# A change to a kernel

A Trainium2 kernel in raw Bass for eight cores. Each change is traced through the code before it is run; then its result is given, and at the end why.

## The inputs

From the reference program:

~~~python
D_MODEL = 1024
BATCH = 8
SEQ = 4096
DEPTH = 1
MLSTM_HEADS = 4
MLSTM_DIM = D_MODEL
MLSTM_HEAD_DIM = MLSTM_DIM // MLSTM_HEADS
MLSTM_CHUNK = 64
CONV_WIDTH = 3
SGU_DIM = D_MODEL
SGU_GROUPS = 8
SGU_GROUP_DIM = SGU_DIM // SGU_GROUPS
SGU_CHUNK = 128
FF_DIM = 4 * D_MODEL
N_BRANCH = 2
N_GATE_ROWS = 4
F_BIAS_LO = 3.0
F_BIAS_HI = 6.0
EPS = 1e-6
IN_SIZES = (2 * MLSTM_DIM, MLSTM_DIM, MLSTM_DIM, SGU_DIM, SGU_DIM, N_BRANCH * D_MODEL, N_GATE_ROWS * MLSTM_HEADS)
D_IN = 2 * MLSTM_DIM + MLSTM_DIM + MLSTM_DIM + SGU_DIM + SGU_DIM + N_BRANCH * D_MODEL + N_GATE_ROWS * MLSTM_HEADS
kernel_name = 'hybrid_mlstm_sgu_block'
def setup_inputs(seed: int = 0) -> dict:
    key = jax.random.key(seed)
    ks = jax.random.split(key, 20)
    D = D_MODEL
    H = MLSTM_HEADS
    nrm = jax.random.normal
    f32 = jnp.float32
    x = nrm(ks[0], (BATCH, SEQ, D), f32)
    c = nrm(ks[1], (BATCH, D), f32)
    w_ada = nrm(ks[2], (DEPTH, D, 6 * D), f32) * (0.5 * D ** -0.5)
    b_ada = 0.01 * nrm(ks[3], (DEPTH, 6 * D), f32)
    norm1_g = 1.0 + 0.01 * nrm(ks[4], (DEPTH, D), f32)
    norm2_g = 1.0 + 0.01 * nrm(ks[5], (DEPTH, D), f32)
    w_in = nrm(ks[6], (DEPTH, D, D_IN), f32) * D ** -0.5
    f_lin = jnp.linspace(F_BIAS_LO, F_BIAS_HI, H, dtype=f32)
    zeros_h = jnp.zeros((H,), f32)
    b_if = jnp.stack([zeros_h, f_lin, zeros_h, f_lin])[None] + 0.1 * nrm(ks[7], (DEPTH, N_GATE_ROWS, H), f32)
    conv_w = nrm(ks[8], (DEPTH, CONV_WIDTH, 2 * MLSTM_DIM), f32) * CONV_WIDTH ** -0.5
    conv_b = 0.01 * nrm(ks[9], (DEPTH, 2 * MLSTM_DIM), f32)
    mh_g = 1.0 + 0.01 * nrm(ks[10], (DEPTH, MLSTM_DIM), f32)
    ln_v_g = 1.0 + 0.01 * nrm(ks[11], (DEPTH, SGU_DIM), f32)
    ln_v_b = 0.01 * nrm(ks[12], (DEPTH, SGU_DIM), f32)
    w_s = nrm(ks[13], (DEPTH, SGU_GROUPS, SGU_CHUNK, SGU_CHUNK), f32) * SGU_CHUNK ** -0.5
    b_s = 1.0 + 0.1 * nrm(ks[14], (DEPTH, SGU_GROUPS, SGU_CHUNK), f32)
    w_out = nrm(ks[15], (DEPTH, D, D), f32) * D ** -0.5
    w1 = nrm(ks[16], (DEPTH, D, FF_DIM), f32) * D ** -0.5
    w2 = nrm(ks[17], (DEPTH, FF_DIM, D), f32) * FF_DIM ** -0.5
    normf_g = 1.0 + 0.01 * nrm(ks[18], (D,), f32)
    return {'x': x, 'c': c, 'w_ada': w_ada, 'b_ada': b_ada, 'norm1_g': norm1_g, 'norm2_g': norm2_g,
            'w_in': w_in, 'b_if': b_if, 'conv_w': conv_w, 'conv_b': conv_b, 'mh_g': mh_g,
            'ln_v_g': ln_v_g, 'ln_v_b': ln_v_b, 'w_s': w_s, 'b_s': b_s, 'w_out': w_out,
            'w1': w1, 'w2': w2, 'normf_g': normf_g}
~~~

## The kernel

This version passes the check below. Parts that the changes do not touch are left out, as marked.

~~~python
import numpy as np
import ml_dtypes
from contextlib import ExitStack
import concourse.bass as bass
import concourse.mybir as mybir
from concourse.bass_utils import run_bass_kernel_spmd
F32 = mybir.dt.float32
BF16 = mybir.dt.bfloat16
ALU = mybir.AluOpType
AF = mybir.ActivationFunctionType
D = 1024
S = 4096
NT = 32
DIN = 8208
EPS = 1e-6
ARENA_WORDS = 52992
ENGS = ["pe", "act", "dve", "pool", "sp"]
class Res:
    __slots__ = ("name", "lw", "rd")
    def __init__(self, name):
        self.name = name
        self.lw = None
        self.rd = []
class DSem:
    __slots__ = ("handle", "n", "last")
    def __init__(self, handle):
        self.handle = handle
        self.n = 0
        self.last = None
# ... lines 30 to 32 left out
SYNC_LAT = 0.35
class Sched:
    def __init__(self):
        self.all = []
        self.res = {}
        self.seg = 0
        self.by_rank = {0}
        self.lead = 0
        self.consts = []
    def R(self, *key):
        r = self.res.get(key)
        if r is None:
            r = Res(key)
            self.res[key] = r
        return r
# ... lines 48 to 69 left out
        def add(d, is_soft=False):
            if d is not None and d.seg == o.seg:
                deps[d.gid] = d
                (soft if is_soft else hard).add(d.gid)
# ... lines 74 to 110 left out
    def alias(self, old, new):
        prev = []
        for key in old:
            r = self.R(*key)
            prev += ([r.lw] if r.lw is not None else []) + r.rd
        prev = list({o.gid: o for o in prev}.values())
        for key in new:
            r = self.R(*key)
            assert r.lw is None, key
            r.rd = list({o.gid: o for o in r.rd + prev}.values())
    def barrier(self):
        self.seg += 1
# ... lines 123 to 228 left out
def build_program(debug=False):
    nc = bass.Bass("TRN2", target_bir_lowering=False)
    SCH = Sched()
    R = SCH.R
    def din(name, shape, dt=F32):
        return nc.dram_tensor(name, list(shape), dt, kind="ExternalInput").ap()
# ... lines 235 to 254 left out
    identb = din("identb", [128, 128], BF16)
    out = nc.dram_tensor("out", [S, D], F32, kind="ExternalOutput").ap()
    sk = "ExternalOutput" if debug else "Internal"
    mod_d = nc.dram_tensor("mod_d", [6 * D], F32, kind=sk).ap()
    mix_d = nc.dram_tensor("mix_d", [S, D], BF16, kind=sk).ap()
    hf_d = [nc.dram_tensor(f"hf{j}_d", [S, 256], F32, kind=sk).ap() for j in range(2)]
    wq_d = [nc.dram_tensor(f"wq{j}_d", [128, 8, 768], BF16, kind=sk).ap() for j in range(4)]
    wg_d = [nc.dram_tensor(f"wg{j}_d", [128, 8, 512], BF16, kind=sk).ap() for j in range(4)]
    mixa_d = nc.dram_tensor("mixa_d", [S, D], BF16, kind=sk).ap()
    w1_d = nc.dram_tensor("w1_d", [8, 128, 8, 512], BF16, kind=sk).ap()
    w2_d = nc.dram_tensor("w2_d", [8, 128, 4, 1024], BF16, kind=sk).ap()
    wo_d = nc.dram_tensor("wo_d", [2, 128, 8, 512], BF16, kind=sk).ap()
    es = ExitStack()
    with es:
        arena = es.enter_context(nc.sbuf_tensor("arena", [128, ARENA_WORDS], F32))
        ps_all = es.enter_context(nc.psum_tensor("ps", [128, 4096], F32))[:, :]
        banks = [ps_all[:, i * 512:(i + 1) * 512] for i in range(8)]
        esem = {e: es.enter_context(nc.semaphore(f"sem_{e}")) for e in ENGS}
        nsem = [0]
        def new_dsem():
            nsem[0] += 1
            return DSem(es.enter_context(nc.semaphore(f"dsem{nsem[0]}")))
        ptr = [0]
        regions = []
        def alloc(shape, dt=F32, res=(), at=None):
            n = 1
            for s_ in shape[1:]:
                n *= s_
            nb = (n * (4 if dt == F32 else 2) + 31) // 32 * 32
            if at is None:
                off = ptr[0]
                ptr[0] += nb
            else:
                off = at
            assert off + nb <= ARENA_WORDS * 4, ("arena overflow", off + nb)
            keys = [k if isinstance(k, tuple) else (k,) for k in res]
            old = []
            for r in regions:
                if r[0] < off + nb and off < r[1]:
                    assert r[2] and keys, ("no owner", shape, r)
                    old += r[2]
            regions.append((off, off + nb, keys))
            if old:
                SCH.alias(old, keys)
            ap = arena[:, off // 4:(off + nb) // 4]
            if dt != F32:
                ap = ap.bitcast(dt)
            ap = ap[:, 0:n]
            if len(shape) == 3:
                ap = ap.rearrange("p (a b) -> p a b", a=shape[1], b=shape[2])
            return ap
        def bank_bf(i):
            return banks[i][:, :].bitcast(BF16)
        def PB(i):
            return R("bank", i)
        def nfree(ap):
            n = 1
            for s_ in ap.shape[1:]:
                n *= s_
            return n
        def E(eng, fn, reads=(), writes=(), occ=0.3):
            return SCH.op(eng, fn, reads, writes, occ=occ)
        def DMA(q, o_ap, i_ap, reads, writes, sem, pace=(), **kw):
            if q == "pool" and sem is None:
                sem = new_dsem()
            nbytes = nfree(o_ap) * o_ap.shape[0] * (4 if o_ap.dtype == F32 else 2)
            return SCH.op(q, lambda e, o_ap=o_ap, i_ap=i_ap, kw=kw: e.dma_start(out=o_ap, in_=i_ap, **kw),
                          reads, writes, dsem=sem, pace=pace, occ=0.4 if q == "sp" else 0.9, lat=3.0 + nbytes / (280e3 if q == 'sp' else 100e3))
        def MMG(items, reads, writes, share=1):
            def fn(e, items=items):
                ins = None
                for (o_, l_, r_, st, sp) in items:
                    ins = e.matmul(o_, l_, r_, start=st, stop=sp)
                return ins
            t = 0.0
            for (o_, l_, r_, st, sp) in items:
                t += max(64, nfree(r_)) * 0.000417 * (4 if l_.dtype == F32 else 1) + 0.0025
            t /= share
            return SCH.op("pe", fn, reads, writes, occ=t, lat=t + 0.15)
        def TRG(items, reads, writes):
            def fn(e, items=items):
                ins = None
                for (o_, i_) in items:
                    ins = e.transpose(o_, i_, ident)
                return ins
            t = 0.065 * len(items)
            return SCH.op("pe", fn, reads, writes, occ=t, lat=t + 0.15)
        def ACTF(o_, i_, func, reads, writes, eng="act", **kw):
            t = 0.17 + nfree(o_) * 0.000833 + (0.19 if "accum_out" in kw else 0.0)
            t += 0.093 * sum(not isinstance(kw.get(n_, 1.0), float) for n_ in ("scale", "bias"))
            return SCH.op("act", lambda e, o_=o_, i_=i_, func=func, kw=kw: e.activation(o_, i_, func, **kw),
                          reads, writes, occ=t)
        def vcost(eng, o_):
            if eng == "dve":
                return 0.16 if nfree(o_) < 16 else 0.18 + nfree(o_) * 0.00104
            return 0.15 + nfree(o_) * 0.0022
        def TS(eng, o_, i_, s1, s2, op0, op1, reads, writes):
            t = vcost(eng, o_) if eng == "dve" else 0.2 + nfree(o_) * 0.0012
            if op1 is None:
                return E(eng, lambda e, o_=o_, i_=i_: e.tensor_scalar(o_, i_, s1, None, op0), reads, writes, t)
            return E(eng, lambda e, o_=o_, i_=i_: e.tensor_scalar(o_, i_, s1, s2, op0, op1), reads, writes, t)
        def TT(eng, o_, a_, b_, op, reads, writes):
            return E(eng, lambda e, o_=o_, a_=a_, b_=b_, op=op: e.tensor_tensor(o_, a_, b_, op), reads, writes,
                     0.6 if op == ALU.pow else vcost(eng, o_))
        def STT(o_, a_, sc, b_, op0, op1, reads, writes):
            return E("dve", lambda e, o_=o_, a_=a_, sc=sc, b_=b_, op0=op0, op1=op1:
                     e.scalar_tensor_tensor(o_, a_, sc, b_, op0, op1), reads, writes, vcost("dve", o_))
        def RSTD(ve_ap, out_ap, r_in, r_out):
            return TT("pool", out_ap, ve_ap, neghalf[:, 0:1], ALU.pow, [r_in, RC], [r_out])
        RC = R("consts")
# ... lines 365 to 379 left out
        cws = alloc([128, 48], res=[("const", 5), "consts"])
# ... lines 381 to 384 left out
        def load_const(n):
            DMA("sp", consts[n][0], consts[n][1], [], [R("const", n)], new_dsem())
# ... lines 387 to 392 left out
        hT4 = hT.rearrange("p (b k n) -> p b k n", b=8, k=8)
        def hTt(kc, i):
            return hT4[:, i // 4, kc, (i % 4) * 128:(i % 4 + 1) * 128]
        base_persist = ptr[0]
        def RH(i):
            return R("hT", i)
        def RMOD(n):
            return [R("mod_d", n + m, j) for m in range(2) for j in range(4)]
# ... lines 401 to 415 left out
        G = alloc([128, 32, 16], F32, ["gates"])
# ... lines 417 to 421 left out
        NXB = 3
# ... lines 423 to 434 left out
        def load_x(i):
            DMA("sp", xb[i % NXB], x[i * 128:(i + 1) * 128, :], [], [R("xb", i % NXB)], xsem[i % NXB])
        load_const(0)
        for kc in range(8):
            DMA("sp", wad[kc], w_ada[kc * 128:(kc + 1) * 128, 0:2048], [], [R("wad", kc)], wasem[kc])
        load_const(1)
        for j in range(4):
            DMA("sp", bada[32 * j:32 * j + 1, :], b_ada[0:1, j * 512:(j + 1) * 512], [], [R("bada", j)], new_dsem())
        load_x(0)
        DMA("sp", n1s, n1gb, [], [R("lgs")], new_dsem())
        load_const(2)
        ACTF(cact, cB, AF.Silu, [R("const", 0)], [R("cact")])
        for kc in range(8):
            MMG([(banks[0][32 * j:32 * j + 1, 0:512], cact[:, kc:kc + 1], wad[kc][:, j * 512:(j + 1) * 512], kc == 0, kc == 7)
                 for j in range(4)], [R("cact"), R("wad", kc)], [PB(0)], share=3)
        for kc in range(8):
            DMA("sp", wad[kc], w_in[kc * 128:(kc + 1) * 128, 4096:6144], [], [R("wad", kc)], wasem[kc])
# ... lines 452 to 463 left out
        DMA("sp", lgs, lngb, [R("B1b"), R("A1b"), R("wad", 3)], [R("lgs")], new_dsem())
        DMA("sp", lbs, lnbb, [], [R("lbs")], new_dsem())
        def cast_uv(kc):
            for m in range(2):
                o_ = wsgu4[:, 2 * m:2 * m + 2, kc, :]
                i_ = wad[kc][:, m * 1024:(m + 1) * 1024].rearrange("p (g n) -> p g n", g=2)
                w_ = [R("wsgu", 2 * m, kc), R("wsgu", 2 * m + 1, kc)]
                if m == 0:
                    ACTF(o_, i_, AF.Copy, [R("wad", kc)], w_)
                else:
                    E("dve", lambda e, o_=o_, i_=i_: e.tensor_copy(o_, i_), [R("wad", kc)], w_, 0.75)
        def load_m(n):
            DMA("sp", wad[n].rearrange("p (k n) -> p k n", k=2), w_in[n * 256:(n + 1) * 256, 7168:8192].rearrange("(kc p) n -> p kc n", p=128),
                [], [R("wad", n)], wasem[n])
        def cast_m(n):
            for j in range(2):
                kc = 2 * n + j
                o_ = wsgu4[:, 4:6, kc, :]
                i_ = wad[n][:, j * 1024:(j + 1) * 1024].rearrange("p (g n) -> p g n", g=2)
                w_ = [R("wsgu", 4, kc), R("wsgu", 5, kc)]
                if j == 0:
                    ACTF(o_, i_, AF.Copy, [R("wad", n)], w_)
                else:
                    E("dve", lambda e, o_=o_, i_=i_: e.tensor_copy(o_, i_), [R("wad", n)], w_, 0.75)
        def norm1_a(i):
            k3 = i % NXB
            ACTF(junk, xb[k3], AF.Square, [R("xb", k3)], [R("junk"), R("ss", i)], accum_out=ss[:, i:i + 1])
            TS("dve", ss[:, 32 + i:33 + i], ss[:, i:i + 1], 1.0 / D, EPS, ALU.mult, ALU.add, [R("ss", i)], [R("ve", i)])
            RSTD(ss[:, 32 + i:33 + i], ss[:, i:i + 1], R("ve", i), R("rs", i))
        def norm1_b(i):
            k3, k2 = i % NXB, i % 2
            e = "dve" if i == 0 else "pool"
            ACTF(xb[k3], xb[k3], AF.Copy, [R("xb", k3), R("rs", i)], [R("xb", k3)], scale=ss[:, i:i + 1])
            TT(e, xb[k3], xb[k3], A1b, ALU.mult, [R("xb", k3), R("A1b")], [R("xb", k3)])
            TT(e, xh[k2], xb[k3], B1b, ALU.add, [R("xb", k3), R("B1b")], [R("xh", k2)])
        def norm1_t(i):
            k2 = i % 2
            TRG([(bank_bf(7)[:, kc * 128:(kc + 1) * 128], xh[k2][:, kc * 128:(kc + 1) * 128]) for kc in range(8)],
                [R("xh", k2), RC], [PB(7)])
            ACTF(hT4[:, i // 4, :, (i % 4) * 128:(i % 4 + 1) * 128], bank_bf(7).rearrange("p (a b) -> p a b", a=8, b=128), AF.Copy,
                 [PB(7)], [RH(i)])
        norm1_a(0)
        norm1_a(1)
        norm1_b(0)
        norm1_t(0)
        for kc in range(8):
# ... lines 510 to 522 left out
        SCH.alias([("wad", 6), ("wad", 7)], [("wst",)])
        mxb_sem = [new_dsem() for _ in range(2)]
        TS("dve", wss, wss, 0.5, None, ALU.mult, None, [R("wss")], [R("wss")])
        TS("dve", bh, bss, 0.5, None, ALU.mult, None, [RC], [R("bh")])
        head_casts = []
        for kind, h in (("q", 0), ("g", 0), ("q", 1), ("q", 2), ("g", 1), ("q", 3), ("g", 2), ("g", 3)):
            gs_ = new_dsem()
            for j in range(3 if kind == "q" else 2):
                for m in range(4):
                    head_casts.append((kind, h, j, m, gs_))
        def cast_next(after):
            if not head_casts:
                return False
            kind, h, j, m, gs_ = head_casts.pop(0)
            if kind == "q":
                dst, c0, rr = wq_d[h][:, 2 * m:2 * m + 2, j * 256:(j + 1) * 256], (0, 1024, 2048)[j] + h * 256, R("wq_d", h, j, m)
            else:
                dst, c0, rr = wg_d[h][:, 2 * m:2 * m + 2, j * 256:(j + 1) * 256], (3072, 6144)[j] + h * 256, R("wg_d", h, j, m)
            DMA("pool", dst, w_in[m * 256:(m + 1) * 256, c0:c0 + 256].rearrange("(kc p) n -> p kc n", p=128), [], [rr], gs_, pace=after)
            return True
        wst_sem = new_dsem()
        b2sem = [new_dsem() for _ in range(4)]
        rowsem = [new_dsem() for _ in range(4)]
        def mod_load(n):
            c0 = 2048 + n * 512
            DMA("sp", wst, w_ada[:, c0:c0 + 512].rearrange("(kc p) n -> p kc n", p=128), [R("ss", 3 + 3 * n)], [R("wst")], wst_sem)
            for j in range(4):
                DMA("sp", bada[32 * j:32 * j + 1, 0:128], b_ada[0:1, c0 + j * 128:c0 + (j + 1) * 128], [], [R("bada", j)], b2sem[j])
        def mod_part(n):
            c0 = 2048 + n * 512
            MMG([(banks[6][32 * j:32 * j + 1, 0:128], cact[:, kc:kc + 1], wst[:, kc, j * 128:(j + 1) * 128], kc == 0, kc == 7)
                 for kc in range(8) for j in range(4)], [R("cact"), R("wst")], [PB(6)], share=3)
            for j in range(4):
                pr = slice(32 * j, 32 * j + 1)
                TT("dve", row[pr, 0:128], banks[6][pr, 0:128], bada[pr, 0:128], ALU.add,
                   [PB(6), R("bada", j)], [R("row", j)])
                DMA("sp", mod_d[c0 + j * 128:c0 + (j + 1) * 128].rearrange("(o n) -> o n", o=1), row[pr, 0:128],
                    [R("row", j)], [R("mod_d", n, j)], rowsem[j])
        def RM(i):
            return R("mix_d", i)
        RG = R("gates")
        def p2_proj(i, gs=(2, 3, 0, 1, 4, 5)):
            for g in gs:
                MMG([(banks[g][:, 0:512], hTt(kc, i), wsgu4[:, g, kc, :],
                      kc == 0, kc == 7) for kc in range(8)], [RH(i)] + [R("wsgu", g, kc) for kc in range(8)], [PB(g)])
        def p2_gates(i):
            MMG([(banks[6][:, 0:16], hTt(kc, i), wg[:, kc, :], kc == 0, kc == 7)
                 for kc in range(8)], [RH(i), R("wg")], [PB(6)])
            TT("dve", G[:, i, :], banks[6][:, 0:16], bifs[:, i * 16:(i + 1) * 16], ALU.add, [PB(6), RC], [RG])
        for kc in range(8):
# ... lines 573 to 625 left out
            DMA("sp", mix_d[i * 128:(i + 1) * 128, :], vn[k], [R("vn", k)], [RM(i)], mxb_sem[k])
        ptr[0] = base_a
        gsc = {nm: alloc([128, 128], F32, [("gsc", nm)]) for nm in ["uF", "sF", "uB", "sB"]}
        wvi = alloc([128, 256], F32, ["wvi"])
        base_heads = ptr[0]
        SPf = alloc([128, 128], F32, ["SPf"], at=base_persist)
        SPb = alloc([128, 128], F32, ["SPb"], at=base_persist + 512)
        tmpe = alloc([128, 128], F32, ["tmpe"], at=base_persist + 1024)
        for (SPx, c0, key) in [(SPf, 4, "SPf"), (SPb, 12, "SPb")]:
            ACTF(tmpe.rearrange("p (a b) -> p a b", a=32, b=4), G[:, :, c0:c0 + 4], AF.Exp, [RG], [R("tmpe")], scale=-1.0)
            ACTF(SPx, tmpe, AF.Ln, [R("tmpe")], [R(key)], bias=1.0)
        MMG([(banks[1][:, 0:128], maskF, SPf, True, True)], [R("SPf"), RC], [PB(1)])
        MMG([(banks[1][:, 128:256], maskB, SPb, True, True)], [R("SPb"), RC], [PB(1)])
        MMG([(banks[1][:, 256:384], ones, SPf, True, True)], [R("SPf"), RC], [PB(1)])
        MMG([(banks[1][:, 384:512], ones, SPb, True, True)], [R("SPb"), RC], [PB(1)])
        for nm, c0 in (("sF", 256), ("sB", 384)):
            ACTF(gsc[nm], banks[1][:, c0:c0 + 128], AF.Exp, [PB(1)], [R("gsc", nm)], scale=-1.0)
        for nm, c0, g0 in (("uF", 0, 0), ("uB", 128, 8)):
            TT("dve", tmpe.rearrange("p (a b) -> p a b", a=32, b=4), banks[1][:, c0:c0 + 128].rearrange("p (a b) -> p a b", a=32, b=4),
               G[:, :, g0:g0 + 4], ALU.add, [PB(1), RG], [R("tmpe")])
            ACTF(gsc[nm], tmpe, AF.Exp, [R("tmpe")], [R("gsc", nm)])
        for ci, nm in enumerate(["F", "B"]):
            ACTF(wvi[:, ci * 128:(ci + 1) * 128], banks[1][:, ci * 128:(ci + 1) * 128], AF.Exp, [PB(1)], [R("wvi")])
        for nm in ["uF", "uB"]:
            TS("dve", gsc[nm], gsc[nm], 1.0 / 16.0, None, ALU.mult, None, [R("gsc", nm)], [R("gsc", nm)])
        NS = 10
        qS, ktS, vS, pS = [None] * NS, [None] * NS, {"B": [None] * NS}, {"B": [None] * NS}
        def slot_alloc(s_):
            qS[s_] = alloc([128, 2, 512], BF16, [("q", s_, j) for j in range(2)])
            ktS[s_] = alloc([128, 4, 256], BF16, [("kt", s_)])
            vS["B"][s_] = alloc([128, 4, 258], BF16, [("v", "B", s_, j) for j in range(2)])
            pS["B"][s_] = alloc([128, 4, 128], BF16, [("P", "B", s_)])
        ptr[0] = base_b
        wqkv = alloc([128, 8, 768], BF16, ["wqkv"])
        kTb = [alloc([128, 2, 512], BF16, [("kT", k, j) for j in range(2)]) for k in range(2)]
        ptr[0] = base_heads
        vS["F"] = [alloc([128, 4, 258], BF16, [("v", "F", k, j) for j in range(2)]) for k in range(2)]
        pS["F"] = [alloc([128, 4, 128], BF16, [("P", "F", k)]) for k in range(2)]
        acc = [alloc([128, 512], F32, [("acc", k)]) for k in range(3)]
        halo = alloc([128, 64], F32, [("halo", c_) for c_ in range(4)]).rearrange("p (c b n) -> p c b n", c=4, b=8)
        slot_alloc(0)
        tg = [alloc([128, 512], F32, [("tg", k)]) for k in range(2)]
        mxo = [alloc([128, 256], BF16, [("mxo", k)]) for k in range(2)]
        assert ptr[0] <= base_b, (ptr[0], base_b)
        ptr[0] = ARENA_WORDS * 4 - 2048
        hs = [alloc([128, 256], F32, [("hs", k)]) for k in range(2)]
        ptr[0] = base_persist
        wqkv_sem = new_dsem()
        Chat, Cbf = {}, {}
        for d_ in "FB":
            Chat[d_] = alloc([128, 2, 257], F32, [("Chat", d_)])
            Cbf[d_] = [alloc([128, 2, 258], BF16, [("Cbf", d_, p)]) for p in range(2)]
        hfo = [alloc([128, 256], F32, [("hfo", k)]) for k in range(2)]
        hfo_sem = [new_dsem() for _ in range(2)]
        hfi = [alloc([128, 256], F32, [("hfi", k)]) for k in range(3)]
        hfi_sem = [new_dsem() for _ in range(3)]
        y2 = [alloc([128, 256], F32, [("y2", k)]) for k in range(2)]
        mxo_sem = [new_dsem() for _ in range(2)]
        mhs = [alloc([128, 256], F32, [("mhs", k)]) for k in range(2)]
        mhs_sem = [new_dsem() for _ in range(2)]
        NSM = 8
        sml = alloc([128, NSM * 8], F32, [(nm, m) for nm in ("sml", "sq") for m in range(NSM)])
        wog = alloc([128, 8, 512], BF16, ["wog"])
        wog_sem = new_dsem()
        for s_ in range(1, NS):
            slot_alloc(s_)
        assert ptr[0] <= base_a, (ptr[0], base_a)
        E("pool", lambda e: e.memset(halo, 0.0), [], [R("halo", c_) for c_ in range(4)])
        def RHF(hh_, i):
            return R("hf_d", hh_ % 2, i)
        def load_qkv(h):
            DMA("sp", wqkv, wq_d[h], [R("wq_d", h, j, m) for j in range(3) for m in range(4)], [R("wqkv")], wqkv_sem)
        def load_og(h):
            DMA("sp", wog, wg_d[h], [R("wg_d", h, j, m) for j in range(2) for m in range(4)], [R("wog")], wog_sem)
            DMA("sp", mhs[h % 2], mhgb[:, h * 256:(h + 1) * 256], [], [R("mhs", h % 2)], mhs_sem[h % 2])
        free_slots = list(range(NS))
        slot_of = {}
        BQ = [0, 1]
        BV, BOG, BN, BD = 2, 3, {"F": 4, "B": 5}, 6
        qctr = [0]
        def conv_w(h, ct):
            return (0 if ct < 2 else 8) + h * 2 + (ct % 2)
        def halo_part(h):
            for ct in range(4):
                MMG([(banks[BV][:, ct * 14:(ct + 1) * 14].rearrange("p (b n) -> p b n", b=7), wqkv[:, kc, ct * 128:(ct + 1) * 128],
                      hT[:, 511 + kc * 512:511 + kc * 512 + 28672].rearrange("p (b n) -> p b n", n=4096)[:, :, 0:3586:3585], kc == 0, kc == 7)
                     for kc in range(8)], [RH(i) for i in range(NT)] + [R("wqkv")], [PB(BV)])
            zz = banks[BV][:, 0:56].rearrange("p (c b n) -> p c b n", c=4, b=7)
            for ct in range(4):
                cti = conv_w(h, ct)
                TS("dve", halo[:, ct, 1:8, 0], zz[:, ct, :, 0], cws[:, cti * 3:cti * 3 + 1], None, ALU.mult, None,
                   [PB(BV), RC], [R("halo", ct)])
                TS("dve", halo[:, ct, 0:7, 1], zz[:, ct, :, 1], cws[:, cti * 3 + 2:cti * 3 + 3], None, ALU.mult, None,
                   [PB(BV), RC], [R("halo", ct)])
        def prep_qk(h, b, ct):
            sl = slot_of[(h, b)]
            bk = BQ[qctr[0] % 2]
            a = qctr[0] % 3
            qctr[0] += 1
            cti = conv_w(h, ct)
            ac = acc[a]
            RA = R("acc", a)
            z = banks[bk]
            MMG([(z[:, 0:512], wqkv[:, kc, ct * 128:(ct + 1) * 128], hT4[:, b, kc, :], kc == 0, kc == 7)
                 for kc in range(8)], [RH(4 * b + j) for j in range(4)] + [R("wqkv")], [PB(bk)])
            ACTF(ac, z[:, 0:512], AF.Copy, [PB(bk), RC], [RA], scale=cws[:, cti * 3 + 1:cti * 3 + 2])
            STT(ac[:, 1:512], z[:, 0:511], cws[:, cti * 3:cti * 3 + 1], ac[:, 1:512], ALU.mult, ALU.add, [PB(bk), RA, RC], [RA])
            STT(ac[:, 0:511], z[:, 1:512], cws[:, cti * 3 + 2:cti * 3 + 3], ac[:, 0:511], ALU.mult, ALU.add, [PB(bk), RA, RC], [RA])
            TT("dve", ac[:, 0:512:511], ac[:, 0:512:511], halo[:, ct, b, :], ALU.add, [RA, R("halo", ct)], [RA])
            if ct < 2:
                ACTF(qS[sl][:, ct, :], ac, AF.Silu, [RA, RC], [R("q", sl, ct)], bias=cbs[:, cti:cti + 1])
            else:
                ACTF(kTb[b % 2][:, ct - 2, :], ac, AF.Silu, [RA, RC], [R("kT", b % 2, ct - 2)], bias=cbs[:, cti:cti + 1])
        def prep_v(h, b, pr):
            sl = slot_of[(h, b)]
            for j in range(2):
                i = 4 * b + 2 * pr + j
                MMG([(banks[BV][:, j * 256:(j + 1) * 256], hTt(kc, i), wqkv[:, kc, 512:768],
                      kc == 0, kc == 7) for kc in range(8)], [RH(i), R("wqkv")], [PB(BV)])
            i0 = 4 * b + 2 * pr
            v3 = banks[BV].rearrange("p (a b) -> p a b", a=2)
            uF2 = gsc["uF"][:, i0 * 4 + h:i0 * 4 + h + 5:4]
            TT("dve", vS["F"][b % 2][:, 2 * pr:2 * pr + 2, 0:256], v3, uF2.unsqueeze(2).to_broadcast([128, 2, 256]), ALU.mult,
               [PB(BV), R("gsc", "uF")], [R("v", "F", b % 2, pr)])
            for j in range(2):
                c_ = (i0 + j) * 4 + h
                ACTF(vS["B"][sl][:, 2 * pr + j, 0:256], banks[BV][:, j * 256:(j + 1) * 256], AF.Copy, [PB(BV), R("gsc", "uB")],
                     [R("v", "B", sl, pr)], scale=gsc["uB"][:, c_:c_ + 1])
        def prep_s(h, b):
            sl = slot_of[(h, b)]
            c0 = 4 * b * 4 + h
            for nm, k_ in (("F", b % 2), ("B", sl)):
                E("pool", lambda e, o_=vS[nm][k_][:, :, 256], i_=gsc["u" + nm][:, c0:c0 + 13:4]: e.tensor_copy(o_, i_),
                  [R("gsc", "u" + nm)], [R("v", nm, k_, 0), R("v", nm, k_, 1)], 0.2)
            kT = kTb[b % 2]
            rk = [R("kT", b % 2, 0), R("kT", b % 2, 1)]
            MMG([(banks[BV][:, c_ * 128:(c_ + 1) * 128], kT[:, j, c_ * 128:(c_ + 1) * 128], qS[sl][:, j, c_ * 128:(c_ + 1) * 128],
                  j == 0, j == 1) for c_ in range(4) for j in range(2)], rk + [R("q", sl, 0), R("q", sl, 1)], [PB(BV)])
            s3 = banks[BV].rearrange("p (a b) -> p a b", a=4)
            for nm, k_, msk in (("F", b % 2, maskF), ("B", sl, maskB)):
                TT("dve", pS[nm][k_], s3, msk.unsqueeze(1).to_broadcast([128, 4, 128]), ALU.mult, [PB(BV), RC],
                   [R("P", nm, k_)])
            TRG([(bank_bf(BV)[:, c_ * 256 + j * 128:c_ * 256 + (j + 1) * 128], kT[:, j, c_ * 128:(c_ + 1) * 128])
                 for c_ in range(4) for j in range(2)], rk + [RC], [PB(BV)])
            ACTF(ktS[sl].rearrange("p a b -> p (a b)"), bank_bf(BV), AF.Copy, [PB(BV)], [R("kt", sl)])
        def prep_part(h, b, m):
            if m == 0:
                if b == 0:
                    load_qkv(h)
                    halo_part(h)
                slot_of[(h, b)] = free_slots.pop(0)
                prep_qk(h, b, 0)
                prep_qk(h, b, 2)
            elif m == 1:
                prep_qk(h, b, 1)
                prep_v(h, b, 0)
            elif m == 2:
                prep_qk(h, b, 3)
                prep_v(h, b, 1)
            else:
                prep_s(h, b)
        parity = {"F": 0, "B": 0}
        def recur(dirn, h, i):
            b, c_ = i // 4, i % 4
            sl = slot_of[(h, b)]
            k_ = b % 2 if dirn == "F" else sl
            first = i == (0 if dirn == "F" else NT - 1)
            last = i == (NT - 1 if dirn == "F" else 0)
            nb = BN[dirn]
            q = qS[sl][:, :, c_ * 128:(c_ + 1) * 128]
            v = vS[dirn][k_][:, c_, 0:257]
            rv = R("v", dirn, k_, c_ // 2)
            rq = [R("q", sl, 0), R("q", sl, 1)]
            p = parity[dirn] % 2
            cb = Cbf[dirn][p]
            items = []
            if not first:
                items += [(banks[nb][:, 0:257], q[:, j, :], cb[:, j, 0:257], j == 0, False) for j in range(2)]
            items += [(banks[nb][:, 0:257], pS[dirn][k_][:, c_, :], v, first, True)]
            MMG(items, rq + [R("Cbf", dirn, p), R("P", dirn, k_), rv], [PB(nb)])
            if last:
                return
            MMG([(banks[BD + j][:, 0:257], ktS[sl][:, c_, j * 128:(j + 1) * 128], v, True, True) for j in range(2)],
                [R("kt", sl), rv], [PB(BD), PB(BD + 1)])
            dC = ps_all[:, BD * 512:(BD + 2) * 512].rearrange("p (a b) -> p a b", a=2)[:, :, 0:257]
            RCh = R("Chat", dirn)
# ... lines 812 to 825 left out
        def chunk_pair(hF, iF, hB, iB):
# ... lines 827 to 830 left out
            RSM = R("sml", t % NSM)
            if hF is not None:
                recur("F", hF, iF)
            if hB is not None:
                bsl = slice(iB * 128, (iB + 1) * 128)
                k3 = t % 3
                DMA("sp", hfi[k3], hf_d[hB % 2][bsl, :], [RHF(hB, iB)], [R("hfi", k3)], hfi_sem[k3])
# ... lines 838 to 840 left out
                RT = R("tg", k2)
# ... lines 842 to 866 left out
                DMA("sp", hf_d[hF % 2][fsl, :], hfo[k2], [R("hfo", k2)], [RHF(hF, iF)], hfo_sem[k2])
# ... lines 868 to 876 left out
                DMA("sp", mixa_d[bsl, hB * 256:(hB + 1) * 256], mxo[k2], [R("mxo", k2)], [R("mixa_d", iB, hB)], mxo_sem[k2])
# ... lines 878 to 890 left out
        for hF in range(5):
            if 1 < hF:
                load_og(hF - 1)
            for k in range(8):
                nxt = hF * 8 + k + 1
                for m in range(4):
                    i = 4 * k + m
                    chunk_pair(hF if hF < 4 else None, i, hF - 1 if hF > 0 else None, NT - 1 - i)
                    if nxt < len(blocks):
                        prep_part(blocks[nxt][0], blocks[nxt][1], m)
                    pace = [R("sml", (pctr[0] - 1) % NSM)]
                    if not cast_next(pace) and pctr[0] % 2 and casts:
                        dst, src, rr = casts.pop(0)
                        DMA("pool", dst, src, [], [rr], None, pace=pace)
                if hF > 0:
                    free_slots.append(slot_of[(hF - 1, 7 - k)])
                if nxt == 5:
                    load_og(0)
        assert not casts and not head_casts
        when = [9] * (ARENA_WORDS // 8)
        def freed(keys, t):
            for r in regions:
                if r[2] and all(k in keys for k in r[2]):
                    for u in range(r[0] // 32, r[1] // 32):
                        when[u] = t
        now = {("wqkv",), ("halo", 0)} | {("kT", k, j) for k in range(2) for j in range(2)} | {("acc", k) for k in range(3)}
        now |= {("v", "F", k, j) for k in range(2) for j in range(2)} | {("P", "F", k) for k in range(2)}
        now |= {("Chat", "F"), ("Cbf", "F", 0), ("Cbf", "F", 1), ("hfo", 0), ("hfo", 1)} | {("halo", c_) for c_ in range(4)}
        for s_ in range(NS):
            now |= {("q", s_, 0), ("q", s_, 1), ("kt", s_), ("v", "B", s_, 0), ("v", "B", s_, 1), ("P", "B", s_)}
        freed(now, 0)
        for k in range(8):
            s_ = slot_of[(3, 7 - k)]
            freed({("q", s_, 0), ("q", s_, 1), ("kt", s_), ("v", "B", s_, 0), ("v", "B", s_, 1), ("P", "B", s_)}, k + 1)
            freed({("hT", 4 * (7 - k) + j) for j in range(4)}, k + 1)
        for u in range(base_ffn // 32):
            when[u] = 99
        def place(shape, dt, res):
# ... lines 929 to 933 left out
            for o_ in range(base_ffn // 32, len(when) - nu + 1):
                m = max(when[o_:o_ + nu])
                if m < 99 and (best is None or m < best[0]):
                    best = (m, o_)
            assert best is not None, ("no room", shape)
# ... lines 939 to 941 left out
        NG = S // 256
# ... lines 943 to 945 left out
        def place_w1(c, parts):
            w = 8 // parts
            pieces_ = [place([128, w, 512], BF16, [("w1s", c, m)]) for m in range(parts)]
            w1s[c] = [(pieces_[kc // w], kc % w, kc // w) for kc in range(8)]
            w1p[c] = pieces_
        def place_w2(c, parts):
            w = 4 // parts
            pieces_ = [place([128, w, 1024], BF16, [("w2s", c, m)]) for m in range(parts)]
            w2s[c] = [(pieces_[f // w], f % w, f // w) for f in range(4)]
            w2p[c] = pieces_
# ... lines 956 to 986 left out
        def load_group(g):
            kg = g % 2
            for s_ in range(2):
                i = 2 * g + s_
                ts_ = slice(i * 128, (i + 1) * 128)
                DMA("sp", mxi[s_], mix_d[ts_, :], [RM(i)], [R("mxi", s_)], mxi_sem[s_])
                DMA("sp", h2t, mixa_d[ts_, :], [R("mixa_d", i, hh_) for hh_ in range(4)], [R("h2t")], mai_sem)
                DMA("sp", xg[kg][s_], x[ts_, :], [], [R("xg", kg, s_)], xg_sem[kg][s_])
                TT("dve", mxi[s_], mxi[s_], h2t, ALU.add, [R("mxi", s_), R("h2t")], [R("mxi", s_)])
        def mix_tr(g, s_):
            TRG([(bank_bf(2)[:, kc * 128:(kc + 1) * 128], mxi[s_][:, kc * 128:(kc + 1) * 128]) for kc in range(8)],
                [R("mxi", s_), RC], [PB(2)])
            ACTF(mT[:, :, s_ * 128:(s_ + 1) * 128], bank_bf(2).rearrange("p (a b) -> p a b", a=8, b=128), AF.Copy,
                 [PB(2)], [R("mT", s_)])
        def mix_out(g, s_, hh):
            cs = slice(hh * 512, (hh + 1) * 512)
            MMG([(banks[2][:, 0:512], mT[:, kc, s_ * 128:(s_ + 1) * 128], wos[hh][:, kc, :], kc == 0, kc == 7)
                 for kc in range(8)], [R("mT", s_), R("wos", hh)], [PB(2)])
            TT("dve", tf[s_][:, cs], banks[2][:, :], g1s[:, cs], ALU.mult, [PB(2), R("g1s")], [R("tf", s_, hh)])
        def resid(g, s_):
            kg = g % 2
            so = ((2 * g + s_) % 32) * 8
            RX = R("xg", kg, s_)
            TT("pool", xg[kg][s_], tf[s_], xg[kg][s_], ALU.add, [R("tf", s_, 0), R("tf", s_, 1), RX], [RX])
            ACTF(h2t, xg[kg][s_], AF.Square, [RX], [R("h2t"), R("s4", so)], accum_out=sm4[:, so:so + 1])
            TS("dve", sm4[:, so + 1:so + 2], sm4[:, so:so + 1], 1.0 / D, EPS, ALU.mult, ALU.add, [R("s4", so)], [R("v4", so)])
            RSTD(sm4[:, so + 1:so + 2], sm4[:, so + 2:so + 3], R("v4", so), R("r4", so))
            TS("dve", h2t, xg[kg][s_], sm4[:, so + 2:so + 3], None, ALU.mult, None, [RX, R("r4", so)], [R("h2t")])
        def h2_tr(g, s_):
            kg = g % 2
            TRG([(bank_bf(2)[:, kc * 128:(kc + 1) * 128], h2t[:, kc * 128:(kc + 1) * 128]) for kc in range(8)],
                [R("h2t"), RC], [PB(2)])
        def h2_ev(g, s_, kcs):
            kg = g % 2
            for kc in kcs:
                o_, i_ = h2T[kg][:, kc, s_ * 128:(s_ + 1) * 128], bank_bf(2)[:, kc * 128:(kc + 1) * 128]
                if kc < 4:
                    ACTF(o_, i_, AF.Identity, [PB(2), R("A2p"), R("B2p")], [R("h2T", kg, s_, kc)],
                         scale=A2p[:, kc:kc + 1], bias=B2p[:, kc:kc + 1])
                else:
                    TS("dve", o_, i_, A2p[:, kc:kc + 1], B2p[:, kc:kc + 1], ALU.mult, ALU.add,
                       [PB(2), R("A2p"), R("B2p")], [R("h2T", kg, s_, kc)])
        fctr = [0]
        order_g = list(range(NG - 1, -1, -1))
        def ffn1(g, ft):
            c3 = fctr[0] % 3
            bk = (0, 1, 3)[c3] if fctr[0] >= 4 else fctr[0] % 2
            fctr[0] += 1
            b4 = ft % 4
            kg = g % 2
            MMG([(banks[bk][:, 0:256], w1s[ft // 4][kc][0][:, w1s[ft // 4][kc][1], (ft % 4) * 128:(ft % 4 + 1) * 128], h2T[kg][:, kc, :], kc == 0, kc == 7)
                 for kc in range(8)], [R("h2T", kg, s_, kc) for s_ in range(2) for kc in range(8)] + [R("w1s", ft // 4, m) for m in range(len(w1p[ft // 4]))], [PB(bk)])
            ACTF(sq4[c3], banks[bk][:, 0:256], AF.Square, [PB(bk)], [R("sq4", c3)])
            STT(fT[b4], banks[bk][:, 0:256], 0.0, sq4[c3], ALU.is_gt, ALU.mult, [PB(bk), R("sq4", c3)], [R("fT", b4)])
        def ffn2(g, ft):
            bk = ft % 4
            for s_ in range(2):
                for hh in range(2):
                    ob_ = 4 + s_ * 2 + hh
                    MMG([(banks[ob_][:, 0:512], fT[bk][:, s_ * 128:(s_ + 1) * 128], w2s[ft // 4][ft % 4][0][:, w2s[ft // 4][ft % 4][1], hh * 512:(hh + 1) * 512],
                          ft == 0, ft == 31)], [R("fT", bk), R("w2s", ft // 4, w2s[ft // 4][ft % 4][2])], [PB(ob_)])
        def evac(g):
            for hh in range(2):
                cs = slice(hh * 512, (hh + 1) * 512)
                TT("dve", tf[0][:, cs], banks[4 + hh][:, :], g2s[:, cs], ALU.mult, [PB(4 + hh), R("g2s")], [R("tf", 0, hh)])
                ACTF(tf[1][:, cs], banks[6 + hh][:, :], AF.Copy, [PB(6 + hh)], [R("tf", 1, hh)])
        def final(g):
            kg = g % 2
            for s_ in range(2):
# ... lines 1056 to 1058 left out
                RX = R("xg", kg, s_)
# ... lines 1060 to 1068 left out
                out_ops.append(DMA("sp", out[ts_, :], tf[s_], rt, [R("out", i)], ob_sem[s_]))
        g0 = order_g[0]
        load_group(g0)
        DMA("sp", wos[0], wo_d[0], [R("wo_d", 0, m) for m in range(2)], [R("wos", 0)], wosem[0])
        DMA("sp", wos[1], wo_d[1], [R("wo_d", 1, m) for m in range(2)], [R("wos", 1)], wosem[1])
        DMA("sp", g1s, mod_d[2048:3072].partition_broadcast(128), RMOD(0), [R("g1s")], gsem[0])
        DMA("sp", A2p, mod_d[4096:5120].rearrange("(c p) -> p c", p=128), RMOD(4), [R("A2p")], gsem[1],
            allow_slow_non_contiguous=True)
        DMA("sp", B2p, mod_d[3072:4096].rearrange("(c p) -> p c", p=128), RMOD(2), [R("B2p")], gsem[2],
            allow_slow_non_contiguous=True)
# ... lines 1079 to 1082 left out
                DMA("sp", p_, w1_d[c][:, m * w:(m + 1) * w, :], [R("w1_d", c, m_) for m_ in range(2)], [R("w1s", c, m)], new_dsem())
            for m, p_ in enumerate(w2p[c]):
                w = 4 // len(w2p[c])
                DMA("sp", p_, w2_d[c][:, m * w:(m + 1) * w, :], [R("w2_d", c, m_) for m_ in range(2)], [R("w2s", c, m)], new_dsem())
        DMA("sp", g2s, mod_d[5120:6144].partition_broadcast(128), RMOD(6), [R("g2s")], gsem[3])
        DMA("sp", nfs, nfgb, [], [R("nfs")], gsem[4])
        def p4_steps(g):
            st = {1: [lambda: load_group(g)], 6: [lambda: mix_tr(g, 0)], 8: [lambda: mix_tr(g, 1)],
                  10: [lambda: mix_out(g, 0, 0)], 11: [lambda: mix_out(g, 0, 1)],
                  12: [lambda: resid(g, 0), lambda: mix_out(g, 1, 0)], 13: [lambda: mix_out(g, 1, 1)],
                  17: [lambda: h2_tr(g, 0), lambda: resid(g, 1)], 23: [lambda: h2_tr(g, 1)]}
            for s_ in range(2):
                for kc in range(0, 8, 2):
                    st.setdefault(17 + 6 * s_ + kc // 2, []).append(lambda s_=s_, kc=kc: h2_ev(g, s_, [kc, kc + 1]))
            return st
# ... lines 1098 to 1147 left out
        def _(h):
            replay("pe", h)
        @block.scalar
        def _(h):
            replay("act", h)
        @block.vector
        def _(h):
            replay("dve", h)
        @block.gpsimd
        def _(h):
            replay("pool", h)
        @block.sync
        def _(h):
            replay("sp", h)
# ... lines 1162 to 1165 left out
    def bc(v):
        return np.ascontiguousarray(np.broadcast_to(np.asarray(v, f).reshape(1, -1), (128, v.size)))
# ... lines 1168 to 1197 left out
def kernel(**inputs):
    inputs = {k: np.asarray(v) for k, v in inputs.items()}
    nc = build_program()
    in_maps = [host_inputs(b, **inputs) for b in range(8)]
    res = run_bass_kernel_spmd(nc, in_maps, core_ids=list(range(8)))
    return np.stack([np.asarray(r["out"], dtype=np.float32) for r in res.results], axis=0)
~~~

## The check

Each version is built for the chip and then run in the instruction-level simulator with its race detector on. The run must end, and the outputs must be finite and agree with the reference within bounds. A version can fail by a data race, a semaphore race, a deadlock, NaN or inf, wrong values, a read of memory that it has not written, or a refusal by the build. The simulator fills memory that was never written with NaN and refuses most reads of bytes that still belong to an earlier tile.

## Change 1, to the kernel above

~~~diff
--- before.py
+++ after.py
@@ -258,7 +258,7 @@
     mod_d = nc.dram_tensor("mod_d", [6 * D], F32, kind=sk).ap()
     mix_d = nc.dram_tensor("mix_d", [S, D], BF16, kind=sk).ap()
     hf_d = [nc.dram_tensor(f"hf{j}_d", [S, 256], F32, kind=sk).ap() for j in range(2)]
-    wq_d = [nc.dram_tensor(f"wq{j}_d", [128, 8, 768], BF16, kind=sk).ap() for j in range(4)]
+    wq_d = [nc.dram_tensor(f"wq{j}_d", [3, 128, 8, 256], BF16, kind=sk).ap() for j in range(4)]
     wg_d = [nc.dram_tensor(f"wg{j}_d", [128, 8, 512], BF16, kind=sk).ap() for j in range(4)]
     mixa_d = nc.dram_tensor("mixa_d", [S, D], BF16, kind=sk).ap()
     w1_d = nc.dram_tensor("w1_d", [8, 128, 8, 512], BF16, kind=sk).ap()
@@ -526,8 +526,8 @@
         TS("dve", bh, bss, 0.5, None, ALU.mult, None, [RC], [R("bh")])
         head_casts = []
         for kind, h in (("q", 0), ("g", 0), ("q", 1), ("q", 2), ("g", 1), ("q", 3), ("g", 2), ("g", 3)):
-            gs_ = new_dsem()
             for j in range(3 if kind == "q" else 2):
+                gs_ = new_dsem()
                 for m in range(4):
                     head_casts.append((kind, h, j, m, gs_))
         def cast_next(after):
@@ -535,7 +535,7 @@
                 return False
             kind, h, j, m, gs_ = head_casts.pop(0)
             if kind == "q":
-                dst, c0, rr = wq_d[h][:, 2 * m:2 * m + 2, j * 256:(j + 1) * 256], (0, 1024, 2048)[j] + h * 256, R("wq_d", h, j, m)
+                dst, c0, rr = wq_d[h][j][:, 2 * m:2 * m + 2, :], (0, 1024, 2048)[j] + h * 256, R("wq_d", h, j, m)
             else:
                 dst, c0, rr = wg_d[h][:, 2 * m:2 * m + 2, j * 256:(j + 1) * 256], (3072, 6144)[j] + h * 256, R("wg_d", h, j, m)
             DMA("pool", dst, w_in[m * 256:(m + 1) * 256, c0:c0 + 256].rearrange("(kc p) n -> p kc n", p=128), [], [rr], gs_, pace=after)
@@ -656,7 +656,7 @@
             vS["B"][s_] = alloc([128, 4, 258], BF16, [("v", "B", s_, j) for j in range(2)])
             pS["B"][s_] = alloc([128, 4, 128], BF16, [("P", "B", s_)])
         ptr[0] = base_b
-        wqkv = alloc([128, 8, 768], BF16, ["wqkv"])
+        wqkv = [alloc([128, 8, 256], BF16, [("wqkv", p_)]) for p_ in range(3)]
         kTb = [alloc([128, 2, 512], BF16, [("kT", k, j) for j in range(2)]) for k in range(2)]
         ptr[0] = base_heads
         vS["F"] = [alloc([128, 4, 258], BF16, [("v", "F", k, j) for j in range(2)]) for k in range(2)]
@@ -670,7 +670,7 @@
         ptr[0] = ARENA_WORDS * 4 - 2048
         hs = [alloc([128, 256], F32, [("hs", k)]) for k in range(2)]
         ptr[0] = base_persist
-        wqkv_sem = new_dsem()
+        wqkv_sem = [new_dsem() for _ in range(3)]
         Chat, Cbf = {}, {}
         for d_ in "FB":
             Chat[d_] = alloc([128, 2, 257], F32, [("Chat", d_)])
@@ -694,7 +694,8 @@
         def RHF(hh_, i):
             return R("hf_d", hh_ % 2, i)
         def load_qkv(h):
-            DMA("sp", wqkv, wq_d[h], [R("wq_d", h, j, m) for j in range(3) for m in range(4)], [R("wqkv")], wqkv_sem)
+            for p_ in range(3):
+                DMA("sp", wqkv[p_], wq_d[h][p_], [R("wq_d", h, p_, m) for m in range(4)], [R("wqkv", p_)], wqkv_sem[p_])
         def load_og(h):
             DMA("sp", wog, wg_d[h], [R("wg_d", h, j, m) for j in range(2) for m in range(4)], [R("wog")], wog_sem)
             DMA("sp", mhs[h % 2], mhgb[:, h * 256:(h + 1) * 256], [], [R("mhs", h % 2)], mhs_sem[h % 2])
@@ -703,20 +704,26 @@
         BQ = [0, 1]
         BV, BOG, BN, BD = 2, 3, {"F": 4, "B": 5}, 6
         qctr = [0]
+        vctr = [0]
+        def next_bv(h, b):
+            vctr[0] += 1
+            return BV if h > 1 or (h == 1 and b > 0) or vctr[0] % 2 else BOG
         def conv_w(h, ct):
             return (0 if ct < 2 else 8) + h * 2 + (ct % 2)
-        def halo_part(h):
-            for ct in range(4):
-                MMG([(banks[BV][:, ct * 14:(ct + 1) * 14].rearrange("p (b n) -> p b n", b=7), wqkv[:, kc, ct * 128:(ct + 1) * 128],
+        def halo_part(h, p_):
+            bv = next_bv(h, 0)
+            for c_ in range(2):
+                MMG([(banks[bv][:, c_ * 14:(c_ + 1) * 14].rearrange("p (b n) -> p b n", b=7), wqkv[p_][:, kc, c_ * 128:(c_ + 1) * 128],
                       hT[:, 511 + kc * 512:511 + kc * 512 + 28672].rearrange("p (b n) -> p b n", n=4096)[:, :, 0:3586:3585], kc == 0, kc == 7)
-                     for kc in range(8)], [RH(i) for i in range(NT)] + [R("wqkv")], [PB(BV)])
-            zz = banks[BV][:, 0:56].rearrange("p (c b n) -> p c b n", c=4, b=7)
-            for ct in range(4):
+                     for kc in range(8)], [RH(i) for i in range(NT)] + [R("wqkv", p_)], [PB(bv)])
+            zz = banks[bv][:, 0:28].rearrange("p (c b n) -> p c b n", c=2, b=7)
+            for c_ in range(2):
+                ct = 2 * p_ + c_
                 cti = conv_w(h, ct)
-                TS("dve", halo[:, ct, 1:8, 0], zz[:, ct, :, 0], cws[:, cti * 3:cti * 3 + 1], None, ALU.mult, None,
-                   [PB(BV), RC], [R("halo", ct)])
-                TS("dve", halo[:, ct, 0:7, 1], zz[:, ct, :, 1], cws[:, cti * 3 + 2:cti * 3 + 3], None, ALU.mult, None,
-                   [PB(BV), RC], [R("halo", ct)])
+                TS("dve", halo[:, ct, 1:8, 0], zz[:, c_, :, 0], cws[:, cti * 3:cti * 3 + 1], None, ALU.mult, None,
+                   [PB(bv), RC], [R("halo", ct)])
+                TS("dve", halo[:, ct, 0:7, 1], zz[:, c_, :, 1], cws[:, cti * 3 + 2:cti * 3 + 3], None, ALU.mult, None,
+                   [PB(bv), RC], [R("halo", ct)])
         def prep_qk(h, b, ct):
             sl = slot_of[(h, b)]
             bk = BQ[qctr[0] % 2]
@@ -726,8 +733,8 @@
             ac = acc[a]
             RA = R("acc", a)
             z = banks[bk]
-            MMG([(z[:, 0:512], wqkv[:, kc, ct * 128:(ct + 1) * 128], hT4[:, b, kc, :], kc == 0, kc == 7)
-                 for kc in range(8)], [RH(4 * b + j) for j in range(4)] + [R("wqkv")], [PB(bk)])
+            MMG([(z[:, 0:512], wqkv[ct // 2][:, kc, (ct % 2) * 128:(ct % 2 + 1) * 128], hT4[:, b, kc, :], kc == 0, kc == 7)
+                 for kc in range(8)], [RH(4 * b + j) for j in range(4)] + [R("wqkv", ct // 2)], [PB(bk)])
             ACTF(ac, z[:, 0:512], AF.Copy, [PB(bk), RC], [RA], scale=cws[:, cti * 3 + 1:cti * 3 + 2])
             STT(ac[:, 1:512], z[:, 0:511], cws[:, cti * 3:cti * 3 + 1], ac[:, 1:512], ALU.mult, ALU.add, [PB(bk), RA, RC], [RA])
             STT(ac[:, 0:511], z[:, 1:512], cws[:, cti * 3 + 2:cti * 3 + 3], ac[:, 0:511], ALU.mult, ALU.add, [PB(bk), RA, RC], [RA])
@@ -737,21 +744,23 @@
             else:
                 ACTF(kTb[b % 2][:, ct - 2, :], ac, AF.Silu, [RA, RC], [R("kT", b % 2, ct - 2)], bias=cbs[:, cti:cti + 1])
         def prep_v(h, b, pr):
+            bv = next_bv(h, b)
             sl = slot_of[(h, b)]
             for j in range(2):
                 i = 4 * b + 2 * pr + j
-                MMG([(banks[BV][:, j * 256:(j + 1) * 256], hTt(kc, i), wqkv[:, kc, 512:768],
-                      kc == 0, kc == 7) for kc in range(8)], [RH(i), R("wqkv")], [PB(BV)])
+                MMG([(banks[bv][:, j * 256:(j + 1) * 256], hTt(kc, i), wqkv[2][:, kc, :],
+                      kc == 0, kc == 7) for kc in range(8)], [RH(i), R("wqkv", 2)], [PB(bv)])
             i0 = 4 * b + 2 * pr
-            v3 = banks[BV].rearrange("p (a b) -> p a b", a=2)
+            v3 = banks[bv].rearrange("p (a b) -> p a b", a=2)
             uF2 = gsc["uF"][:, i0 * 4 + h:i0 * 4 + h + 5:4]
             TT("dve", vS["F"][b % 2][:, 2 * pr:2 * pr + 2, 0:256], v3, uF2.unsqueeze(2).to_broadcast([128, 2, 256]), ALU.mult,
-               [PB(BV), R("gsc", "uF")], [R("v", "F", b % 2, pr)])
+               [PB(bv), R("gsc", "uF")], [R("v", "F", b % 2, pr)])
             for j in range(2):
                 c_ = (i0 + j) * 4 + h
-                ACTF(vS["B"][sl][:, 2 * pr + j, 0:256], banks[BV][:, j * 256:(j + 1) * 256], AF.Copy, [PB(BV), R("gsc", "uB")],
+                ACTF(vS["B"][sl][:, 2 * pr + j, 0:256], banks[bv][:, j * 256:(j + 1) * 256], AF.Copy, [PB(bv), R("gsc", "uB")],
                      [R("v", "B", sl, pr)], scale=gsc["uB"][:, c_:c_ + 1])
         def prep_s(h, b):
+            bv = next_bv(h, b)
             sl = slot_of[(h, b)]
             c0 = 4 * b * 4 + h
             for nm, k_ in (("F", b % 2), ("B", sl)):
@@ -759,25 +768,28 @@
                   [R("gsc", "u" + nm)], [R("v", nm, k_, 0), R("v", nm, k_, 1)], 0.2)
             kT = kTb[b % 2]
             rk = [R("kT", b % 2, 0), R("kT", b % 2, 1)]
-            MMG([(banks[BV][:, c_ * 128:(c_ + 1) * 128], kT[:, j, c_ * 128:(c_ + 1) * 128], qS[sl][:, j, c_ * 128:(c_ + 1) * 128],
-                  j == 0, j == 1) for c_ in range(4) for j in range(2)], rk + [R("q", sl, 0), R("q", sl, 1)], [PB(BV)])
-            s3 = banks[BV].rearrange("p (a b) -> p a b", a=4)
+            MMG([(banks[bv][:, c_ * 128:(c_ + 1) * 128], kT[:, j, c_ * 128:(c_ + 1) * 128], qS[sl][:, j, c_ * 128:(c_ + 1) * 128],
+                  j == 0, j == 1) for c_ in range(4) for j in range(2)], rk + [R("q", sl, 0), R("q", sl, 1)], [PB(bv)])
+            s3 = banks[bv].rearrange("p (a b) -> p a b", a=4)
             for nm, k_, msk in (("F", b % 2, maskF), ("B", sl, maskB)):
-                TT("dve", pS[nm][k_], s3, msk.unsqueeze(1).to_broadcast([128, 4, 128]), ALU.mult, [PB(BV), RC],
+                TT("dve", pS[nm][k_], s3, msk.unsqueeze(1).to_broadcast([128, 4, 128]), ALU.mult, [PB(bv), RC],
                    [R("P", nm, k_)])
-            TRG([(bank_bf(BV)[:, c_ * 256 + j * 128:c_ * 256 + (j + 1) * 128], kT[:, j, c_ * 128:(c_ + 1) * 128])
-                 for c_ in range(4) for j in range(2)], rk + [RC], [PB(BV)])
-            ACTF(ktS[sl].rearrange("p a b -> p (a b)"), bank_bf(BV), AF.Copy, [PB(BV)], [R("kt", sl)])
+            bv = next_bv(h, b)
+            TRG([(bank_bf(bv)[:, c_ * 256 + j * 128:c_ * 256 + (j + 1) * 128], kT[:, j, c_ * 128:(c_ + 1) * 128])
+                 for c_ in range(4) for j in range(2)], rk + [RC], [PB(bv)])
+            ACTF(ktS[sl].rearrange("p a b -> p (a b)"), bank_bf(bv), AF.Copy, [PB(bv)], [R("kt", sl)])
         def prep_part(h, b, m):
             if m == 0:
                 if b == 0:
                     load_qkv(h)
-                    halo_part(h)
+                    halo_part(h, 0)
                 slot_of[(h, b)] = free_slots.pop(0)
                 prep_qk(h, b, 0)
+                prep_qk(h, b, 1)
+            elif m == 1:
+                if b == 0:
+                    halo_part(h, 1)
                 prep_qk(h, b, 2)
-            elif m == 1:
-                prep_qk(h, b, 1)
                 prep_v(h, b, 0)
             elif m == 2:
                 prep_qk(h, b, 3)
@@ -913,7 +925,7 @@
                 if r[2] and all(k in keys for k in r[2]):
                     for u in range(r[0] // 32, r[1] // 32):
                         when[u] = t
-        now = {("wqkv",), ("halo", 0)} | {("kT", k, j) for k in range(2) for j in range(2)} | {("acc", k) for k in range(3)}
+        now = {("wqkv", p_) for p_ in range(3)} | {("kT", k, j) for k in range(2) for j in range(2)} | {("acc", k) for k in range(3)}
         now |= {("v", "F", k, j) for k in range(2) for j in range(2)} | {("P", "F", k) for k in range(2)}
         now |= {("Chat", "F"), ("Cbf", "F", 0), ("Cbf", "F", 1), ("hfo", 0), ("hfo", 1)} | {("halo", c_) for c_ in range(4)}
         for s_ in range(NS):
~~~

### Trace

1. The hunks in order.
- `wq_d[j]` goes from `[128, 8, 768]` to `[3, 128, 8, 256]`.
- `gs_` moves inside the `j` loop, giving one semaphore per (kind, h, j).
- The cast destination becomes `wq_d[h][j][:, 2m:2m+2, :]`.
- `wqkv` becomes three `[128, 8, 256]` tiles with keys `("wqkv", p_)`; `wqkv_sem` becomes a list of three.
- `load_qkv` issues three DMAs.
- `next_bv` alternates banks 2 and 3 for early blocks.
- `halo_part(h, p_)` handles two of the four ct.
- `prep_qk`, `prep_v` and `prep_s` use the split tiles and `bv`.
- `prep_part` runs ct 0, 1 at m=0 and ct 2 at m=1, with the second halo half there.
- The `now` set gets the new keys.

2. DRAM shapes. `wq_d[h][j]` is `[128, 8, 256]`, and its slice `[128, 2, 256]` matches `w_in[m*256:(m+1)*256, c0:c0+256].rearrange("(kc p) n -> p kc n", p=128)`, where 256 rows give kc=2. With m = 0..3, kc pairs 0-1 through 6-7 are written, so all eight are filled for each j. The load `wqkv[p_] <- wq_d[h][p_]` is `[128, 8, 256]` on both sides. The j order (q, k, v at offsets 0, 1024, 2048) equals the old column blocks: `wqkv[0]` is q, `wqkv[1]` k, `wqkv[2]` v.

3. Are the piece loads ordered after their casts? Load p_ reads `R("wq_d", h, p_, m)` for four m, and the casts write exactly those names with j = p_. Could a wait be met by other increments? With one semaphore for all twelve casts, a load waiting on only four of them could be met by increments of others. The moved `gs_ = new_dsem()` closes that: the four casts on one semaphore are exactly the four a load needs, so the wait is for that semaphore's whole total. The Trainium skill's DMA page warns that an intermediate count says nothing about which bytes landed; a full total does not suffer from this. For "g", `load_og` reads both j, so it waits on two semaphores in full.

4. Does every cast precede its load in program order? Casts keep their order: q0 (12), g0 (8), q1 (12). Block (0,0) must be prepared before the main loop, whose calls lie in unprinted lines, and the list order is unchanged. `load_qkv(1)` comes at hF=0, k=7, m=0, after 28 in-loop `cast_next` calls; 32 casts are needed and the 12 of q0 already have to precede the loop, so at least 40 are traced. Nothing here differs from before.

5. SBUF space. Old `wqkv`: 8*768*2 = 12288 bytes. New: three of 8*256*2 = 4096, total 12288, each a multiple of 32. `kTb` starts at the same offset. `alloc` calls `SCH.alias(old, keys)` per tile, and the keys are new, so `assert r.lw is None` holds. Each piece inherits only the earlier owners that it overlaps, which suffices.

6. `now`: `freed` needs every key of a region. Each piece region has one key `("wqkv", p_)`, all present. The dropped `("halo", 0)` is added again by `{("halo", c_) for c_ in range(4)}` in the next-but-one line. The FFN placement therefore sees the same free units.

7. Reuse of `wqkv[p_]` for the next head. Load of piece p_ writes `R("wqkv", p_)`. Readers declare: `halo_part` `R("wqkv", p_)`, `prep_qk` `R("wqkv", ct // 2)`, `prep_v` `R("wqkv", 2)`. Operand check: ct=3 uses `wqkv[1][:, kc, 128:256]`, old columns 384:512, correct. ct=1 uses `wqkv[0]` columns 128:256, correct. `prep_v` uses all 256 of `wqkv[2]`, old 512:768. No printed reader of the old key `("wqkv",)` remains.

8. Halo values. p_=0, c_=0: columns 0:14; c_=1: 14:28; `zz` views 0:28 as c=2, b=7, n=2, the layout that was written. ct = 2*p_+c_ gives 0, 1 then 2, 3. Does the second group's start flag damage the first? Each group's eight kc finish before the next begins; the PSUM page says the flag clears bits, not data, so the first group's sums remain.

9. Is halo written before use? m=0, b=0: `halo_part(h, 0)` then ct 0, 1. m=1: `halo_part(h, 1)` then ct 2; m=2: ct 3. Each `prep_qk` adds `halo[:, ct, b, :]` under `R("halo", ct)` after its writer. The untouched edge entries (b=0, n=0 and b=7, n=1) come from the memset. Overwriting for the next head follows the previous head's b=7 reads through the same names.

10. All work of a block still precedes `prep_s` at m=3: q 0, 1 at m=0, kT 0 at m=1, kT 1 at m=2, v pairs at m=1 and m=2. `acc` and BQ rotate by `qctr` as before.

11. Bank choice. Block (0,0): vctr 1 → bank 2 (halo 0), 2 → 3 (halo 1), 3 → 2 (v pair 0), 4 → 3 (v pair 1), 5 → 2 (scores), 6 → 3 (transposes). Every consumer uses the local `bv` and `PB(bv)`, evaluated at trace time; the second `bv = next_bv(h, b)` comes after the score reads are built. Each full-bank read has full writes: 2*256, 4*128 and 1024 bf16.

12. Can bank 3 clobber an output-gate product held in BOG? Blocks with h=0 and (1,0) are traced before hF=1; (1,0) is prepared at hF=0, k=7, where `chunk_pair` gets hB=None. From (1,1) on, `next_bv` returns BV. The gate code is partly left out, but `wog` serves the backward head, absent in hF=0. Other bank 3 uses are ordered by `PB(3)`.

13. Semaphores: head casts go from 8 to 4*3+4*2 = 20, and `wqkv_sem` adds 2, so 14 more. Printed ones, with about 36 unnamed cast semaphores and the FFN loads, come to roughly 160; the exact total needs unprinted placement lines, but the 256 on the core, of which some are reserved, looks distant.

14. Weighing. No fault was met. The riskiest new access is the per-piece load of `wq_d`, closed by `gs_ = new_dsem()` inside the j loop; next is bank 3, closed by `PB(3)`. The remaining doubt is the semaphore total and unprinted lines. A pass is forecast.

Verdict before the run: it passes the check (chance of passing: 89 in 100).

### Result

The version passed the check. It also gave the right result on a Trainium2 chip.

## Why change 1 passed

A near version failed with a semaphore race:

~~~text
SemaphoreRace: SP (I-32197) waits for semaphore $135 dsem31 >= 64, which can be met by Pool (I-29430) (incremented it to 16), Pool (I-29443) (incremented it to 32), Pool (I-29459) (incremented it to 48), Pool (I-29468) (incremented it to 64) and also by Pool (I-29512) (incremented it to 144), Pool (I-29523) (incremented it to 160), Pool (I-29534) (incremented it to 176), Pool (I-29545) (incremented it to 192): on hardware the wait may pass after either.
~~~

From that version to this one (the hunks that bear on the fault; 3 others are left out):

~~~diff
--- before.py
+++ after.py
@@ -527,6 +527,6 @@
         head_casts = []
         for kind, h in (("q", 0), ("g", 0), ("q", 1), ("q", 2), ("g", 1), ("q", 3), ("g", 2), ("g", 3)):
-            gs_ = new_dsem()
             for j in range(3 if kind == "q" else 2):
+                gs_ = new_dsem()
                 for m in range(4):
                     head_casts.append((kind, h, j, m, gs_))
~~~

The risk is the piecewise load. `load_qkv` now waits for four casts, `[R("wq_d", h, p_, m) for m in range(4)]`, instead of all twelve. The line that keeps this right is `gs_ = new_dsem()` inside `for j`: each semaphore counts only the four casts that one piece needs, so the wait is for its full 4 × 16 = 64.

The near version kept one semaphore per (kind, head). Its load waited for `dsem31 >= 64`, which the message says can be met by the Pool increments to 16, 32, 48 and 64, and also by those to 144 through 192. By the order of `head_casts` the first four are j = 0 and the last four j = 2, which piece 0 does not need. Why the j = 1 counts of 80 to 128 are not named, the printed lines do not show.

The rule is in both the message and the skill's DMA page: DMAs in flight that share a semaphore can fill each other's counts, so a count short of the full total proves that data landed only if each increment that it leaves out is ordered after the wait or after the increments that it counts. The kernel before the change was safe because its single load named all twelve casts, the whole 192.

The bank hunks carry no fault: every reader uses the same `bv` and `PB(bv)`.

The trace in hindsight. Step 3 decided it: it named the fault of one semaphore for twelve casts and the moved line that closes it, which is what the near run reported. Recounted: at least 40 casts traced against 32 needed, 12288 bytes before and after, six `vctr` values for block (0,0), 14 more semaphores. Step 12 rested partly on left-out lines of `chunk_pair`, and step 13's "roughly 160" was an estimate over unprinted lines; the id `$135` for `dsem31` suggests that numbering starts well above zero, so the margin may be smaller than "distant" implies. The pass settles both doubts for this version: the semaphores fit and bank 3 is free when used.

To carry over. When one load is split into pieces that each wait for only some of the DMAs counted on a shared semaphore, check that each piece's producers have a semaphore whose whole total that piece awaits, or that each increment its wait leaves out is ordered after the wait or after the increments that it counts.
